# A change to a kernel

A Trainium2 kernel in Tile. Each change is traced through the code before it is run; then its result is given, and at the end why.

## The inputs

From the reference program:

~~~python
D_MODEL = 1024
BATCH = 1
SEQ = 256
DEPTH = 2
N_MEM = 256
DN_HEADS = 4
DN_DK = 128
DN_DV = 128
DN_CONV = 4
DN_CHUNK = 64
SWA_HEADS = 8
SWA_KV_HEADS = 2
SWA_DH = 64
WINDOW = 128
XA_HEADS = 4
XA_DH = 128
D_FF = 2816
N_BRANCH = 3
BRANCH_W = 512
DEEPNORM_ALPHA = (2 * DEPTH) ** 0.25
DEEPNORM_BETA = (8 * DEPTH) ** -0.25
LN_EPS = 1e-5
RMS_EPS = 1e-6
NEG_INF = -1e30
IN_SPLITS = (DN_HEADS * DN_DK, DN_HEADS * DN_DK, DN_HEADS * DN_DV, DN_HEADS, DN_HEADS,
             DN_HEADS * DN_DV, SWA_HEADS * SWA_DH, SWA_KV_HEADS * SWA_DH, SWA_KV_HEADS * SWA_DH,
             XA_HEADS * XA_DH, N_BRANCH * D_MODEL)
D_IN = sum(IN_SPLITS)
VALUE_SEGMENTS = (2, 8)
GROUP_WIDTH = D_MODEL // 4
N_GROUPS = 5
MIX_WIDTH = N_GROUPS * GROUP_WIDTH
POOL_WINDOWS = (2, 4, 8, 16)
POOL_CH = GROUP_WIDTH // len(POOL_WINDOWS)
CONV_WIDTH = 31
SHORT_CONV_WIDTH = 3
DIFF_HEADS = 4
DIFF_HEAD_DIM = GROUP_WIDTH // (2 * DIFF_HEADS)
MEM_HEADS = 4
Q_BLOCK = 128
PEER_HEADS = 8
def setup_inputs(seed=0):
    out = dict(first_inputs(seed))
    for name, value in second_inputs(seed + 1).items():
        if name != "x":
            out[name + "_2"] = value
    return out
def setup_inputs(seed=0):
    import zlib
    import numpy as np
    out = dict(_drawn_inputs(seed))
    spreads = {}
    factors = {'mem': 4.434,
     'mem_ln_g': 8.0,
     'mem_ln_b': 8.0,
     'dn_a_log': 2.8,
     'dn_norm_w': 8.0,
     'swa_sinks': 8.0,
     'w_mem_kv': 3.291,
     'conv_ln_g_2': 5.393,
     'conv_ln_b_2': 5.619,
     'diff_qk_norm_2': 5.92,
     'diff_subln_2': 6.026,
     'mem_norm_2': 4.252,
     'mem_qk_norm_2': 4.002,
     'group_norm_2': 2.775,
     'norm_ffn_2': 7.8}
    for name, (base, spread) in spreads.items():
        noise = np.random.default_rng([zlib.crc32(name.encode()), seed]).standard_normal(out[name].shape)
        drawn = base * np.exp(spread * noise) if base else spread * noise
        out[name] = __import__('jax').numpy.asarray(drawn.astype(out[name].dtype))
    for name, factor in factors.items():
        out[name] = (out[name] * factor).astype(out[name].dtype)
    return out
~~~

## The kernel

This version passes the check below. Parts that the changes do not touch are left out, as marked.

~~~python
import math
from contextlib import ExitStack, contextmanager
import numpy as np
import concourse.bass as bass
import concourse.tile as tile
from concourse import mybir
F32 = mybir.dt.float32
F32R = mybir.dt.float32r
BF = mybir.dt.bfloat16
I32 = mybir.dt.int32
U32 = mybir.dt.uint32
AF = mybir.ActivationFunctionType
# ... lines 13 to 15 left out
P = 128
T = 256
D = 1024
L = 2
NT = T // P
KT = D // P
FF = 2816
NF = FF // P
NEG = -1e30
ALPHA = (2 * L) ** 0.25
LN_EPS = 1e-5
EPS = 1e-6
HEADS = 8
TOPK = 16
NKEYS = 128
PAIRS = ((0, 1, 16, 0), (1, 4, 8, 16), (4, 16, 3, 40))
NPAIRS = 76
ORDER = ("as0 kn_ as1 ds0 ci dp0 cp kt_ ds1 cd cn0 si dg0 dp1 cn1 "
         "ms0 so0 co0 so1 ms1 mp0 pi mp1 co1 mg0 dg1 mg1 po0 po1")
TAG = {"cn": "acc", "co": "acc", "so": "tr", "po": "mm", "dp": "tr", "dg": "tr", "ms": "mm", "mp": "mm", "mg": "tr"}
GROUPS = (3, 1, 4, 2, 0)
RSQRT = (13.313403283195806, -0.9034896865760271, 1.706789710660393, -4.242013564945326, 5.26538938184724)
# ... lines 38 to 43 stand in the diff
SW_PERM = np.concatenate([np.r_[64 * f:64 * f + 64, 64 * (f + 4):64 * (f + 4) + 64] for f in range(4)])
ROWS = [("a_log", 4), ("dt_bias", 4), ("dn_norm", 128), ("sinks", 8), ("pool_scale", 256), ("conv_g", 256),
        ("conv_b", 256), ("qk_norm", 64), ("lam", 128), ("subln", 64), ("mem_qk", 128)]
ROW_AT = {}
_o = 0
for _n, _w in ROWS:
    ROW_AT[_n] = (_o, _w)
    _o += _w
NROW = _o
def _kunits(w, ncol, kper):
    K, N = w.shape
    w = w.reshape(K // (P * kper), kper, P, N // ncol, ncol)
    return np.ascontiguousarray(w.transpose(3, 0, 2, 1, 4)).reshape(N // ncol, K // (P * kper), P, kper * ncol)
def _cols(v):
    return np.moveaxis(v.reshape((-1, P) + v.shape[1:]), 0, 1)
def _layout(a):
    o = {}
    tok = lambda v: np.ascontiguousarray(_cols(v.reshape(T, D)))
    o["x"], o["mem"], o["mem2"] = tok(a["x"]), tok(a["mem"]), tok(a["mem_2"])
    for k in ("1", "2"):
        gu = a[f"ffn{k}_w_gu"].reshape(L, KT, P, 2, NF, P)
        o["gu" + k] = np.ascontiguousarray(gu.transpose(0, 4, 2, 1, 3, 5)).reshape(L, NF, P, KT * 2 * P)
        dn = a[f"ffn{k}_w_down"].reshape(L, NF // 2, 2, P, D)
        o["dn" + k] = np.ascontiguousarray(dn.transpose(0, 1, 3, 2, 4)).reshape(L, NF // 2, P, 2 * D)
# ... lines 68 to 70 left out
    ws = np.concatenate([dk, dq, dv, xq, sq[:, :, SW_PERM], sk], axis=2)
    o["win_t"] = np.stack([_kunits(ws[l][:, :20 * P], 2 * P, KT)[:, 0] for l in range(L)])
    o["win_k"] = np.stack([_kunits(ws[l][:, 20 * P:], P, KT)[0, 0] for l in range(L)])
# ... lines 74 to 77 left out
    o["wmk"] = np.stack([_kunits(wm[l][:, :512], 2 * P, KT)[:, 0] for l in range(L)])
    o["wmv"] = np.stack([_kunits(wm[l][:, 512:], 512, 4)[0] for l in range(L)])
# ... lines 80 to 82 left out
    o["wout"] = np.ascontiguousarray(a["w_out"].reshape(L, 4, 2, P, D).transpose(0, 1, 3, 2, 4)).reshape(L, 4, P, 2 * D)
    w2 = a["w_in_2"]
    cs = np.concatenate([w2[:, :, 256:768], w2[:, :, 1536:2304]], axis=2)
    o["win2_t"] = np.stack([_kunits(cs[l], 2 * P, KT)[:, 0] for l in range(L)])
    dm = np.concatenate([w2[:, :, 768:1536], w2[:, :, 2304:]], axis=2)
    o["win2_s"] = np.stack([_kunits(dm[l], 512, 4) for l in range(L)])
    o["win2_p"] = np.stack([_kunits(w2[l][:, :256], 256, KT)[0, 0] for l in range(L)])
    o["wmem2"] = np.stack([_kunits(a["w_mem_kv_2"][l], 512, 4)[0] for l in range(L)])
    wo = a["w_out_2"].reshape(L, 5, 2, P, D)
    o["wout2"] = np.ascontiguousarray(wo.transpose(0, 1, 3, 2, 4)).reshape(L, 5, P, 2 * D)
    o["wq"] = np.stack([_kunits(a["peer_wq_2"][l], 2 * P, KT)[:, 0] for l in range(L)])
    o["subk"] = np.ascontiguousarray(a["peer_subkeys_2"].transpose(0, 1, 4, 2, 3)).reshape(L, HEADS, P, 2 * NKEYS)
    o["puv"] = np.concatenate([a["peer_u_2"], a["peer_v_2"]], axis=2).reshape(L * NEXP, 2 * D)
# ... lines 96 to 114 left out
    o["ln"] = np.concatenate([np.stack([a["ln_g"], a["ln_b"]], axis=2).reshape(L * 3, 2 * D),
                              np.stack([a["mem_ln_g"], a["mem_ln_b"]]).reshape(1, 2 * D)])
# ... lines 117 to 119 left out
def _constants():
# ... lines 121 to 137 left out
    for g, w in enumerate((2, 4, 8, 16)):
        lo, hi = np.clip(t - w // 2, 0, T), np.clip(t + w // 2, 0, T)
        inside = (t[None, :] >= lo[:, None]) & (t[None, :] < hi[:, None])
        pool[g] = (inside / (hi - lo)[:, None] - np.eye(T)).T
# ... lines 142 to 148 left out
class _Kernel:
# ... lines 150 to 159 left out
    def space(self, name):
        with self.tc.tile_pool(name=name, bufs=1, reuse_waits="tile") as self.work:
# ... lines 162 to 164 left out
    def load(self, src, n, pieces):
        raw = self.ring.tile([P, 2048], F32, tag="raw", name="raw", bufs=3)
        m = n // pieces
# ... lines 168 to 170 left out
    def unit(self, src, k, n, share=0, place=None, parts=2, pieces=1):
        raw = self.load(src, k * n, pieces)
        w, m = ([], []), k * n // parts
        for i in range(parts):
            r = raw[:, i * m:i * m + m]
            hi, lo = ((place or self.in_ring)(c, m) for c in ("hi", "lo"))
            self.nc.scalar.copy(hi, r)
            c = m - m * min(max(share - 8 + 8 * (i + 1) // parts, 0), 8 // parts) * parts // 8
            for engine, a, b in ((self.nc.vector, 0, c), (self.nc.gpsimd, c, m)):
                if a < b:
                    engine.tensor_tensor(lo[:, a:b], r[:, a:b], hi[:, a:b].bitcast(F32), op=OP.subtract)
            for t, out in zip((hi, lo), w):
                out += [t[:, n * j:n * j + n] for j in range(k // parts)] or [t]
        return w
    def in_ring(self, kind, n):
        return self.ring.tile([P, 1024], F32R, tag=kind, name=kind, bufs=4)[:, :n]
    def in_work(self, bufs, kinds=("hi", "lo")):
        def place(kind, n):
            if kind not in kinds:
                return self.in_ring(kind, n)
            return self.work.tile([P, 1024], F32R, tag="hx", name="hx", bufs=bufs)[:, :n]
        return place
    def mm3(self, out, A, B, first, last):
        for n, (i, j) in enumerate(((0, 0), (0, 1), (1, 0))):
            self.nc.tensor.matmul(out, A[i], B[j], start=first and n == 0, stop=last and n == 2)
    def feat(self, out, w, xt, c0):
        for k in range(KT):
            self.mm3(out.rearrange("p (t c) -> p t c", t=NT), [t[k][:, c0:c0 + P] for t in w], [t[:, :, k] for t in xt],
                     k == 0, k == KT - 1)
    def toks(self, outs, w, xt, k0, first, last):
        nk = len(w[0])
        for k in range(nk):
            for tt in range(NT):
                self.mm3(outs[tt], [t[:, tt, k0 + k] for t in xt], [t[k] for t in w],
                         first and k == 0, last and k == nk - 1)
    def toks_first(self, outs, ws, xt):
        for tt in range(NT):
            k0, n = 0, sum(len(w[0]) for w in ws)
            for w in ws:
                for k in range(len(w[0])):
                    self.mm3(outs[tt], [t[:, tt, k0] for t in xt], [t[k] for t in w], k0 == 0, k0 == n - 1)
                    k0 += 1
    def cols_first(self, name, ws, xt):
        out = []
        for tt in range(NT):
            p = self.bank([2, 2 * P], "mm", name)
            for i, w in enumerate(ws):
                for k in range(KT):
                    self.mm3(p[:, i], [t[:, tt, k] for t in xt], [t[k] for t in w], k == 0, k == KT - 1)
# ... lines 220 to 233 left out
    def transposed(self, x, nk, xt, tt, tag="tr", k0=0):
# ... lines 235 to 243 left out
    def norm(self, x, xn, gb, eps):
# ... lines 245 to 252 left out
        for h in range(2):
            sl = slice(512 * h, 512 * h + 512)
            nc.vector.scalar_tensor_tensor(xn[:, sl], x[:, sl], mv[:, 0:1], gb[:, 0, sl], op0=OP.subtract, op1=OP.mult)
            nc.vector.scalar_tensor_tensor(xn[:, sl], xn[:, sl], r, gb[:, 1, sl], op0=OP.mult, op1=OP.add)
    def rms(self, x, xn, g, n, eps=EPS):
# ... lines 258 to 260 left out
        parts = [slice(i, min(i + 512, n)) for i in range(0, n, 512)]
        for i, sl in enumerate(parts):
            nc.scalar.activation(xn[:, sl], x[:, sl], AF.Square, accum_out=ss[:, i:i + 1])
        if len(parts) > 1:
            nc.vector.tensor_add(ss[:, 0:1], ss[:, 0:1], ss[:, 1:2])
        self.rsqrt(r, ss[:, 0:1], 1.0 / n, eps)
        for sl in parts:
            nc.vector.scalar_tensor_tensor(xn[:, sl], x[:, sl], r, g[:, sl], op0=OP.mult, op1=OP.mult)
        return r
    def xt_tiles(self):
        return [self.state.tile([P, NT, KT, P], F32R, tag=f"xt{i}", name=f"xt{i}", bufs=1) for i in range(2)]
# ... lines 272 to 284 left out
        for h in range(nh):
            nc.scalar.activation(s[:, h], s[:, h], AF.Exp, bias=m[:, h:h + 1], accum_out=z[:, h:h + 1])
        if extra is not None:
            nc.vector.tensor_add(z, z, e)
        nc.vector.reciprocal(z, z)
        return z
    def setup(self):
        nc, a = self.nc, self.a
        self.ident = self.const.tile([P, P], F32, name="ident")
        nc.sync.dma_start(self.ident, a["c_ident"])
    def load_small(self, l, n=NROW):
        self.rows = self.work.tile([P, n], F32, name="rows", bufs=1)
        self.bcast(self.rows, self.a["rows"][l, :n], n)
        self.pc = self.work.tile([P, 116], F32, name="pc", bufs=1)
        self.nc.sync.dma_start(self.pc, self.a["pc"][l])
    def ffn(self, l, which, xt, side=(), early=None):
        nc = self.nc
# ... lines 302 to 308 stand in the diff
            s = self.work.tile([P, 2, P], F32, tag="silu", name="silu", bufs=2)
            h = self.work.tile([P, 2, P], F32, tag="hid", name="hid", bufs=2)
            nc.scalar.activation(s, p[:, :, :P], AF.Silu)
            nc.vector.tensor_mul(h, p[:, :, P:], s)
            self.transposed(h.rearrange("p a b -> p (a b)"), 2, ht, tt)
        for f in range(2, NF):
            w = self.unit(gu[l, f], KT, 2 * P)
            p = self.bank([2, T], "mm", "p_gu")
            for j in range(2):
                self.feat(p[:, j], w, xt, j * P)
            s = self.work.tile([P, T], F32, tag="silu", name="silu", bufs=2)
            h = self.work.tile([P, T], F32, tag="hid", name="hid", bufs=2)
            nc.scalar.activation(s, p[:, 0], AF.Silu)
            nc.vector.tensor_mul(h, p[:, 1], s)
            h = h.rearrange("p (t c) -> p t c", t=NT)
            nc.scalar.copy(ht[0][:, :, f], h)
            nc.vector.tensor_tensor(ht[1][:, :, f], h, ht[0][:, :, f].bitcast(F32), op=OP.subtract)
            if side and f % 3 == 2:
# ... lines 327 to 333 stand in the diff
            for j in range(2):
                for tt in tts:
                    for h in hs:
                        r = [t[2 * j + h] if len(t) == 4 else t[j][:, 512 * h:512 * h + 512] for t in w]
                        self.mm3(y[tt][h], [t[:, tt, at(b) + j] for t in lhs(b)], r,
                                 b == 0 and j == 0, b == n - 1 and j == 1)
        m = n - len(places)
        for b in range(m):
            part(b, unit(b), range(NT), range(2))
        last = [(m + i, unit(m + i, place=place, parts=parts)) for i, place in enumerate(places)]
        for tt in range(NT):
            for h in range(2):
                for b, w in last:
                    part(b, w, (tt,), (h,))
    def add_norm(self, l, i, x, y, coef, then=None):
        nc = self.nc
        gb = self.work.tile([P, 2, D], F32, tag="gb", name="gb", bufs=1)
        self.bcast(gb.rearrange("p a b -> p (a b)"), self.a["ln"][3 * l + i], 2 * D)
        xt = self.xt_tiles()
        for tt in range(NT):
# ... lines 354 to 360 left out
            else:
                self.transposed(z, KT, xt, tt)
        return xt
    def x_tile(self, tt):
        return self.state.tile([P, D], F32, tag=f"x{tt}", name=f"x{tt}", bufs=1)
    def mem_side(self, src, norm, row):
        memT = [self.work.tile([P, NT, KT, P], F32R, tag=f"memT{i}", name=f"memT{i}", bufs=1) for i in range(2)]
        gb = self.work.tile([P, 2, D], F32, tag="gb", name="mgb", bufs=1)
        def step(tt):
            if tt == 0:
                if norm == "ln":
                    self.bcast(gb.rearrange("p a b -> p (a b)"), row, 2 * D)
                else:
                    self.bcast(gb[:, 0], row, D)
            m = self.work.tile([P, D], F32, tag="m", name="m", bufs=1)
            self.nc.sync.dma_start(m, src[:, tt])
            if norm == "ln":
                self.norm(m, m, gb, LN_EPS)
            else:
                n = self.work.tile([P, D], F32, tag="mn", name="mn", bufs=1)
                self.rms(m, n, gb[:, 0], D)
                m = n
            self.transposed(m, KT, memT, tt)
        return memT, [lambda tt=tt: step(tt) for tt in range(NT)]
    def mem_kv(self, l, memT, pool):
        nc = self.nc
# ... lines 387 to 400 stand in the diff
        return kT, v
    def mem_kv2(self, l, memT):
# ... lines 403 to 409 stand in the diff
            self.nc.scalar.copy(v[:, tt], p[tt][:, 256:])
        return k, v
    def project(self, l, b, xt, tag="mm"):
        w = self.unit(self.a["win_t"][l, b], KT, 2 * P, LO)
        p = self.bank([2, T], tag, "p_c")
        for j in range(2):
            self.feat(p[:, j], w, xt, j * P)
        return p
    def b2(self, name):
        return self.work.tile([P, 4, P], F32, tag="b2", name=name, bufs=NB2)
    def mixer(self, l, x, xt, merged):
        nc, a, W = self.nc, self.a, self.work
        rows, pc = self.rows, self.pc
        sq = W.tile([P, 12, P], F32, name="sq_c", bufs=1)
        nc.sync.dma_start(sq, a["c_sq"])
        self.tri, self.maskT, self.maskA = (sq[:, j] for j in range(3))
# ... lines 426 to 430 left out
        for c in range(2):
            p = [self.bank([512], "acc", "p_s") for _ in range(NT)]
            self.toks_first([q[:, :324] for q in p], [self.unit(a["win_s"][l, c, kh], 4, 324) for kh in range(2)], xt)
# ... lines 434 to 440 left out
        for b in range(6):
            p = self.project(l, b, xt, "mm")
# ... lines 443 to 463 left out
    def out_proj(self, l, merged):
        mt = self.xt_tiles()
        for tt in range(NT):
            self.transposed(merged[:, tt], KT, mt, tt)
        y = [[self.bank([512], "acc", "p_y") for _ in range(2)] for _ in range(NT)]
        self.down(y, lambda b, **k: self.unit(self.a["wout"][l, b], 2, D, 0, **k), 4, lambda b: mt, lambda b: 2 * b,
                  (None, None, self.in_work(8), self.in_work(8)))
        return y
    def gates(self, l, n, halves, xt):
        nc = self.nc
        out = {}
        for h in halves:
            p = [self.bank([512], "mm", "p_g") for _ in range(NT)]
            for kh in range(2):
                w = self.unit(self.a["win_g"][l, 2 * n + h, kh], 4, 512, LO)
                self.toks(p, w, xt, 4 * kh, kh == 0, kh == 1)
            for tt in range(NT):
                g = out[h, tt] = self.work.tile([P, 512], F32, tag="gate", name="gate", bufs=6)
                nc.scalar.activation(g, p[tt], AF.Tanh, scale=0.5)
        return out
    def branch(self, l, n, halves, o, gates, merged):
        nc = self.nc
        for h in halves:
            w = self.unit(self.a["wbr"][l, n, h], 4, 512, LO)
# ... lines 488 to 496 left out
    def deltanet(self, conv, small, zz, rows):
        nc, W = self.nc, self.work
# ... lines 499 to 529 left out
        for tt in range(NT):
# ... lines 531 to 548 left out
        kb = W.tile([P, NT, H], F32, name="kb", bufs=1)
        nc.vector.tensor_scalar(kb, be, 0.5, None, op0=OP.mult)
# ... lines 551 to 572 left out
        for tt in range(NT):
# ... lines 574 to 580 left out
        for tt in range(NT):
# ... lines 582 to 594 left out
        for tt in range(NT):
# ... lines 596 to 661 left out
        for tt in range(NT):
# ... lines 663 to 679 left out
    def o_tiles(self):
        return [self.work.tile([P, NT, 4, P], F32R, tag=f"oat{i}", name=f"oat{i}", bufs=1) for i in range(2)]
    def cross(self, l, xt):
        nc, W = self.nc, self.work
        kT, v = self.memkv[l]
        qs = []
        for b in range(6, 8):
            q = W.tile([P, 2, T], F32, tag="aq", name="aq", bufs=2)
            nc.scalar.copy(q, self.project(l, b, xt))
# ... lines 689 to 691 left out
        for tt in range(NT):
# ... lines 693 to 699 left out
        for tt, (s, z) in enumerate(soft):
# ... lines 701 to 709 left out
    def probs_T(self, s, blocks, tag="tr"):
        nc = self.nc
        pT = self.work.tile([P, 8, P], F32, tag="pT", name="pT", bufs=1)
# ... lines 713 to 720 left out
    def window(self, l, xt, small, rows):
        nc, W = self.nc, self.work
        sink = rows[:, ROW_AT["sinks"][0]:ROW_AT["sinks"][0] + 8]
        qs = []
        for b in range(8, 10):
            q = W.tile([P, 2, T], F32, tag="aq", name="aq", bufs=2)
            nc.scalar.copy(q, self.project(l, b, xt))
            qs.append(q)
        w = self.unit(self.a["win_k"][l], KT, P, LO)
# ... lines 730 to 736 left out
        def scores(tt, g):
# ... lines 738 to 765 left out
        scores(*steps[0])
        for here, following in zip(steps, steps[1:] + [None]):
            if following:
                scores(*following)
            values(*here)
        return oT
    def first(self):
        nc, a, tc = self.nc, self.a, self.tc
        x = [self.x_tile(tt) for tt in range(NT)]
        xt = self.xt_tiles()
        self.memkv, self.memkv2 = {}, {}
        mems = [(a["mem"], "ln", a["ln"][3 * L])] * 2 + [(a["mem2"], "rms", a["nrm"][2 * L + l]) for l in range(L)]
        with tc.tile_pool(name="kv", bufs=1) as kv:
            for l in range(L):
                for k in range(2):
                    n = 2 * l + k
                    with self.space(f"f{n}"):
                        early = None
                        if n == 0:
                            def start(tt):
                                nc.sync.dma_start(x[tt], a["x"][:, tt])
                                self.transposed(x[tt], KT, xt, tt)
                            start(0)
                            early = lambda: (start(1), self.load_gain(0))
                        memT, side = self.mem_side(*mems[n])
                        y = self.ffn(l, str(k + 1), xt, side, early)
# ... lines 792 to 796 left out
                    if k == 0:
                        with self.space(f"m{l}"):
                            merged = self.work.tile([P, NT, D], F32, name="merged", bufs=1)
# ... lines 800 to 815 left out
    def to_feat(self, x, out, nk, tt, tag="tr"):
# ... lines 817 to 820 left out
    def to_tok(self, x, tt, tag="mm"):
# ... lines 822 to 825 left out
    def group(self, g, y, tt, eps=EPS, tag="mm"):
        if g not in self.cat:
            self.cat[g] = [self.work.tile([P, NT, 2, P], F32R, name=f"cat{g}_{i}", bufs=1) for i in range(2)]
        n = self.work.tile([P, 256], F32, tag="gn" + tag, name="gn", bufs=1 if tag == "mm" else 2)
        self.rms(y, n, self.gn[:, 256 * g:256 * g + 256], 256, eps)
        self.transposed(n, 2, self.cat[g], tt, tag)
    def mix2(self, l, x, xt):
        nc, a, W = self.nc, self.a, self.work
        rows, pc = self.rows, self.pc
        row = lambda n: rows[:, ROW_AT[n][0]:ROW_AT[n][0] + ROW_AT[n][1]]
        self.cat = {}
        self.gn = W.tile([P, 1280], F32, name="gnorm", bufs=1)
        self.bcast(self.gn, a["gnorm"][l], 1280)
        convpw = W.tile([P, 2, 256], F32, name="convpw", bufs=1)
        nc.sync.dma_start(convpw.rearrange("p a b -> p (a b)"), a["convpw"][l])
        poolw = W.tile([P, 2, P], F32, name="poolw", bufs=1)
        nc.sync.dma_start(poolw.rearrange("p a b -> p (a b)"), a["poolw"][l])
        poolc = W.tile([P, 4, NT, T], F32, tag="big", name="poolc", bufs=2)
        nc.sync.dma_start(poolc, a["c_pool"])
# ... lines 845 to 851 stand in the diff
            return p
        S = {}
        stage = lambda f: S.__setitem__(f.__name__, f)
        dq = W.tile([P, 2, T], F32, name="dqT", bufs=1)
        dk = W.tile([P, 2, T], F32, name="dkT", bufs=1)
        dv = W.tile([P, NT, 256], F32, name="dv", bufs=1)
        mq = W.tile([P, 2, T], F32, name="mqT", bufs=1)
        mk = W.tile([P, 2, T], F32, name="mmk", bufs=1)
# ... lines 860 to 866 stand in the diff
                        n = W.tile([P, 256], F32, tag="gntr", name="dn_", bufs=2)
                        self.headnorm(p[tt][:, 256 * i:256 * i + 256].rearrange("p (h c) -> p h c", h=8),
                                      n.rearrange("p (h c) -> p h c", h=8), 8, 32, row("qk_norm")[:, 32 * i:32 * i + 32])
                        self.to_feat(n, t, 2, tt)
                else:
                    nc.scalar.copy(dv[:, tt], p[tt][:, :256])
                    n = W.tile([P, 256], F32, tag="gntr", name="mn_", bufs=2)
                    self.headnorm(p[tt][:, 256:].rearrange("p (h c) -> p h c", h=4),
                                  n.rearrange("p (h c) -> p h c", h=4), 4, 64, row("mem_qk")[:, :64])
                    self.to_feat(n, mq, 2, tt)
        S["as0"], S["as1"] = lambda: attention(0), lambda: attention(1)
        @stage
        def kn_():
            k = self.memkv2[l][0]
            for tt in range(NT):
                self.headnorm(k[:, tt].rearrange("p (h c) -> p h c", h=4), kn[tt].rearrange("p (h c) -> p h c", h=4), 4, 64,
# ... lines 883 to 911 left out
        def cp():
            p = self.bank([2, T], "mm", "p_cv")
            for k0 in range(0, 31, 4):
                dg = W.tile([P, 4, P], F32, tag="dg", name="dg", bufs=2)
                for k in range(k0, min(k0 + 4, 31)):
                    nc.scalar.activation(dg[:, k - k0], self.ident, AF.Copy, scale=pc[:, 79 + k:80 + k])
                    nc.tensor.matmul(p[:, 0], dg[:, k - k0], hp[:, 1, k:k + T], start=k == 0, stop=k == 30)
# ... lines 919 to 939 left out
        sc = W.tile([P, 2, T], F32, name="sc3", bufs=1)
        @stage
        def si():
# ... lines 943 to 947 left out
            for j in range(2):
                at = 110 + 3 * j
                nc.scalar.activation(sc[:, j], sh[:, j], AF.Copy, scale=pc[:, at + 1:at + 2])
                nc.vector.scalar_tensor_tensor(sc[:, j, 1:], sh[:, j, :T - 1], pc[:, at:at + 1], sc[:, j, 1:], op0=OP.mult, op1=OP.add)
                nc.vector.scalar_tensor_tensor(sc[:, j, :T - 1], sh[:, j, 1:], pc[:, at + 2:at + 3], sc[:, j, :T - 1], op0=OP.mult, op1=OP.add)
            nc.vector.tensor_mul(sc, sc, sb)
        pT = W.tile([P, 2, T], F32, name="poolT", bufs=1)
        @stage
        def pi():
            up = W.tile([P, NT, 256], F32, name="up", bufs=1)
            w = self.unit(a["win2_p"][l], KT, 256)
# ... lines 959 to 972 left out
                nc.tensor.matmul(p[:, f * P:(f + 1) * P], pT[:, f, tt * P:(tt + 1) * P], poolw[:, f], start=True, stop=True)
            y = W.tile([P, 256], F32, tag="gf", name="py", bufs=1)
            nc.vector.tensor_tensor(y, p[:, :256], row("pool_scale"), op=OP.mult)
            self.group(0, y, tt, tag=TAG["po"])
        for tt in range(NT):
            S[f"cn{tt}"], S[f"co{tt}"] = lambda tt=tt: conv_norm(tt), lambda tt=tt: conv_out(tt)
            S[f"so{tt}"] = lambda tt=tt: self.group(3, self.to_tok(sc, tt, TAG["so"]), tt, tag=TAG["so"])
            S[f"po{tt}"] = lambda tt=tt: pool_out(tt)
        for f in ORDER.split():
            S.pop(f)()
        assert not S
        y = [[self.bank([512], "acc", "p_y") for _ in range(2)] for _ in range(NT)]
        order = GROUPS
        big = {}
        def place(kind, n):
            if kind not in big:
# ... lines 989 to 995 stand in the diff
        nc, W = self.nc, self.work
        lam_init = 0.8 - 0.6 * math.exp(-0.3 * l)
        lp = row("lam")
        lt = self.small.tile([P, 32], F32, name="lt")
        ls = self.small.tile([P, 2], F32, name="ls")
        lam = self.small.tile([P, 1], F32, name="lam")
        for i in range(2):
            nc.vector.scalar_tensor_tensor(lt, lp[:, 64 * i:64 * i + 32], 1.0, lp[:, 64 * i + 32:64 * i + 64],
                                           op0=OP.mult, op1=OP.mult, accum_out=ls[:, i:i + 1])
        nc.scalar.activation(ls, ls, AF.Exp)
        nc.vector.scalar_tensor_tensor(lam, ls[:, 0:1], lam_init, ls[:, 1:2], op0=OP.add, op1=OP.subtract)
        sub = self.small.tile([P, 64], F32, name="sub")
        nc.vector.tensor_scalar(sub, row("subln"), 1.0 - lam_init, None, op0=OP.mult)
        prob, out = {}, {}
        def scores(tt):
            s = W.tile([P, 8, T], F32, tag="ds", name="ds", bufs=2)
# ... lines 1012 to 1035 left out
        return scores, values, lambda tt: self.group(2, out[tt].rearrange("p h c -> p (h c)"), tt, tag=TAG["dg"])
    def memory(self, l, qT, kT):
        nc, W = self.nc, self.work
        v = self.memkv2[l][1]
        prob, out = {}, {}
        def scores(tt):
# ... lines 1042 to 1048 left out
                nc.scalar.activation(s.rearrange("p (f j) t -> p j f t", j=2)[:, j], ps[j], AF.Copy, scale=0.125)
            prob[tt] = s, self.softmax(s, 4, T)
        def values(tt):
            s, z = prob[tt]
            pT = self.probs_T(s, [(h, kt) for h in range(4) for kt in range(NT)], TAG["mp"])
            p = self.bank([4, 64], TAG["mp"], "p_mo")
            for h in range(4):
                for kt in range(NT):
                    nc.tensor.matmul(p[:, h], pT[:, NT * h + kt], v[:, kt, 64 * h:64 * h + 64], start=kt == 0, stop=kt == 1)
            y = out[tt] = W.tile([P, 4, 64], F32, tag="gy", name="my", bufs=2)
            nc.vector.tensor_tensor(y, p, z.unsqueeze(2).to_broadcast([P, 4, 64]), op=OP.mult)
        return scores, values, lambda tt: self.group(4, out[tt].rearrange("p h c -> p (h c)"), tt, tag=TAG["mg"])
    def rms_xt(self, x, xt, tt):
        n = self.work.tile([P, D], F32, tag="mn", name="xn", bufs=1)
        self.rms(x, n, self.gain, D)
        self.transposed(n, KT, xt, tt)
    def add_rms(self, x, y, xt, tt):
# ... lines 1066 to 1072 stand in the diff
        self.gain = self.state.tile([P, D], F32, tag="gain", name="gain", bufs=1)
        self.bcast(self.gain, self.a["nrm"][i], D)
    def peer(self, l, x, xt, y_in):
        nc, a, W = self.nc, self.a, self.work
        idx = W.tile([P, NT, HEADS, TOPK], U32, name="idx", bufs=1)
# ... lines 1078 to 1084 stand in the diff
            for i in range(2):
                sl = slice(512 * i, 512 * i + 512)
                nc.vector.tensor_tensor(x[tt][:, sl], y_in[tt][i], x[tt][:, sl], op=OP.add)
                nc.vector.tensor_tensor(xg[tt][:, sl], x[tt][:, sl], self.gain[:, sl], op=OP.mult)
                self.transposed(xg[tt][:, sl], KT // 2, xt, tt, k0=i * KT // 2)
                yield
            for i in range(2):
                sl = slice(512 * i, 512 * i + 512)
                t = W.tile([P, 512], F32, tag="sqs", name="sqs", bufs=1)
                nc.scalar.activation(t, x[tt][:, sl], AF.Square, accum_out=ss[:, i:i + 1])
            nc.vector.tensor_add(ss[:, 0:1], ss[:, 0:1], ss[:, 1:2])
            self.rsqrt(r, ss[:, 0:1], 1.0 / D, EPS)
        def top16(v, vo, io):
            nc.vector.max(vo[:, 0:8], v)
            nc.vector.max_index(io[:, 0:8], vo[:, 0:8], v)
            nc.vector.match_replace(v, vo[:, 0:8], v, -3e38)
            nc.vector.max(vo[:, 8:16], v)
            nc.vector.max_index(io[:, 8:16], vo[:, 8:16], v)
# ... lines 1103 to 1114 stand in the diff
        def project(h, t0=0, t1=NT):
            if h not in heads:
                weights(h)
            w, subk, q = heads[h]
            cs = slice(t0 * P, t1 * P)
            p = self.bank([2, T], "mm", "p_q")
            if t1 - t0 == NT:
                for j in range(2):
                    self.feat(p[:, j], w, xt, j * P)
                nc.scalar.copy(q, p)
            else:
                for k in range(KT):
                    self.mm3(p[:, 0], [t[:, t0, k] for t in xt], [t[k] for t in w], k == 0, k == KT - 1)
                qt = W.tile([P, T], F32, tag="qt", name="qt", bufs=1)
                nc.scalar.copy(qt, p[:, 0])
                p = self.bank([4, P], "tr", "p_qT")
                for j in range(2):
# ... lines 1132 to 1138 stand in the diff
            tv = W.tile([P, 2, TOPK], F32, tag="tv", name="tv", bufs=2)
            ti = W.tile([P, 2, TOPK], U32, tag="ti", name="ti", bufs=2)
            for j in range(2):
                top16(sc[:, j], tv[:, j], ti[:, j])
                yield
            c = W.tile([P, NPAIRS], F32, tag="cand", name="cand", bufs=2)
            for a0, a1, w, at in PAIRS:
                nc.vector.tensor_tensor(c[:, at:at + (a1 - a0) * w].rearrange("p (a b) -> p a b", b=w),
                                        tv[:, 0, a0:a1].unsqueeze(2).to_broadcast([P, a1 - a0, w]),
                                        tv[:, 1, :w].unsqueeze(1).to_broadcast([P, a1 - a0, w]), op=OP.add)
            best, ci = small("best"), small("ci", U32)
            top16(c, best, ci)
            yield
            ids = W.tile([P, 2, TOPK], F32, tag="ids", name="ids", bufs=2)
            nc.vector.tensor_copy(ids, ti)
            cf, ai, ab, i1, i2 = small("cf"), small("ai", I32), small("ab"), small("i1"), small("i2")
            nc.vector.tensor_copy(cf, ci)
            nc.vector.tensor_scalar(i1, cf, -11.5, 1.0 / 8.0, op0=OP.add, op1=OP.mult)
            nc.vector.tensor_scalar(i2, cf, -29.0, 1.0 / 3.0, op0=OP.add, op1=OP.mult)
            nc.vector.scalar_tensor_tensor(ai, i1, 0.0, i2, op0=OP.max, op1=OP.max)
            nc.vector.tensor_copy(ab, ai)
            nc.vector.tensor_scalar(i1, ab, 8.0, 8.0, op0=OP.mult, op1=OP.add)
            nc.vector.tensor_scalar(i2, ab, 3.0, 28.0, op0=OP.mult, op1=OP.add)
            nc.vector.scalar_tensor_tensor(i1, ab, 16.0, i1, op0=OP.mult, op1=OP.min)
            nc.vector.tensor_tensor(i1, i1, i2, op=OP.min)
            nc.vector.tensor_tensor(cf, cf, i1, op=OP.subtract)
            yield
            for j, (pos, out) in enumerate(((ab, i1), (cf, i2))):
                e = W.tile([P, TOPK, TOPK], F32, tag="eq", name="eq", bufs=2)
                nc.vector.tensor_tensor(e, pos.unsqueeze(2).to_broadcast([P, TOPK, TOPK]),
                                        self.iota[:, :TOPK].unsqueeze(1).to_broadcast([P, TOPK, TOPK]), op=OP.is_equal)
                nc.vector.tensor_tensor(e, e, ids[:, j].unsqueeze(1).to_broadcast([P, TOPK, TOPK]), op=OP.mult)
                nc.vector.tensor_reduce(out, e, axis=AX.X, op=OP.add)
                if j == 0:
                    yield
            nc.vector.scalar_tensor_tensor(i1, i1, float(NKEYS), i2, op0=OP.mult, op1=OP.add)
            chosen = nc.vector.tensor_scalar(idx[:, tt, h], i1, float(l * NEXP), None, op0=OP.add)
            if not dots:
                dots.append(chosen)
            z = small("pz", k=1)
            m = small("pm", k=1)
            g = gate[:, tt, h]
            nc.vector.tensor_scalar(m, best[:, 0:1], -1.0, None, op0=OP.mult)
            nc.scalar.activation(g, best, AF.Exp, bias=m, accum_out=z)
            nc.vector.reciprocal(z, z)
            nc.vector.tensor_scalar(g, g, z, None, op0=OP.mult)
        y = [[self.bank([512], "acc", "p_y") for _ in range(2)] for _ in range(NT)]
        def expert(tt, h, k):
            n = TOPK * h + k
            if uv:
                r = uv.pop(0)
            elif tt == NT - 1 and n % 11 in (0, 4, 7) and n < (108 if l + 1 < L else 128):
                r = self.ring.tile([P, 2 * D], F32, tag="raw", name="raw", bufs=3)
            else:
                r = W.tile([P, 2 * D], F32, tag="uv", name="uv", bufs=GBUFS)
            nc.gpsimd.indirect_dma_start(out=r, out_offset=None, in_=a["puv"],
                                         in_offset=bass.IndirectOffsetOnAxis(ap=idx[:, tt, h, k:k + 1], axis=0))
            act, wt = [W.tile([P, 1], F32, tag=nm, name=nm, bufs=4) for nm in ("act", "wt")]
            dot = nc.vector.scalar_tensor_tensor(r[:, :D], r[:, :D], 1.0, xg[tt], op0=OP.mult, op1=OP.mult, accum_out=act)
            dots.append(dot)
            beside(dot)
            nc.scalar.activation(wt, act, AF.Gelu, scale=rs[tt])
            nc.scalar.activation(wt, wt, AF.Copy, scale=gate[:, tt, h, k:k + 1])
            dg = W.tile([P, P], F32, tag="dgw", name="dgw", bufs=4)
            nc.scalar.activation(dg, self.ident, AF.Copy, scale=wt)
            for half in range(2):
                nc.tensor.matmul(y[tt][half], dg, r[:, D + 512 * half:D + 512 * half + 512],
                                 start=n == 0, stop=n == HEADS * TOPK - 1)
        def at_once(steps):
# ... lines 1208 to 1219 stand in the diff
            yield from arrive(1)
            if l + 1 < L:
                self.load_gain(l + 1)
            for h in range(2):
                yield
                project(h, 1)
        def ahead(h):
            project(h)
            yield
        todo = [(3, late())]
        for h in range(2, HEADS):
            todo += [(TOPK * h - 22, ahead(h)), (TOPK * h - 14, route(0, h))]
        for h in range(HEADS):
            todo.append((TOPK * (HEADS + h) - 20, route(1, h)))
        todo.sort(key=lambda t: t[0])
        def beside(dot):
            if todo and todo[0][0] <= len(dots) - 2:
                with self.tc.issue_after(dot.ins):
# ... lines 1238 to 1241 left out
        for tt in range(NT):
            for h in range(HEADS):
                for k in range(TOPK):
# ... lines 1245 to 1266 left out
        for tt in range(NT):
# ... lines 1268 to 1277 left out
def kernel(**inputs):
# ... lines 1279 to 1286 left out
    for name, v in host.items():
        arrays[f"in_{name}_dram"] = v
        aps[name] = nc.dram_tensor(f"in_{name}_dram", v.shape, _mybir.dt.from_np(v.dtype), kind="ExternalInput").ap()
    out = nc.dram_tensor("out_0_dram", (1, T, D), _mybir.dt.float32, kind="ExternalOutput").ap()
# ... lines 1291 to 1294 left out
~~~

## The check

Each version is built for the chip and then run in the instruction-level simulator with its race detector on. The run must end, and the outputs must be finite and agree with the reference within bounds. A version can fail by a data race, a semaphore race, a deadlock, NaN or inf, wrong values, a read of memory that it has not written, or a refusal by the build. The simulator fills memory that was never written with NaN and refuses most reads of bytes that still belong to an earlier tile. Tile gives a tile its slot at its first write; tiles of one tag take their slots in the order in which the code first writes them, while other ready work may be reordered; a deadlock over slots is found when the kernel is built.

## Change 1, to the kernel above

~~~diff
--- before.py
+++ after.py
@@ -38,6 +38,7 @@
 NEXP = NKEYS * NKEYS
 GBUFS = 8
 XG_AT = 3
+AHEAD = 400
 NB2 = 17
 LO = 4
 BANKS = {"mm": 2, "acc": 4, "tr": 2}
@@ -302,7 +303,8 @@
         ht = [self.work.tile([P, NT, NF, P], F32R, tag=f"ht{i}", name=f"ht{i}", bufs=1) for i in range(2)]
         gu, dn = self.a["gu" + which], self.a["dn" + which]
         side = list(side)
-        ws = [self.unit(gu[l, f], KT, 2 * P, LO if early else 8, pieces=2 if early else 1) for f in range(2)]
+        ws = [self.unit(gu[l, f], KT, 2 * P, LO if early else 0, None if early else self.in_work(8), pieces=2 if early else 1)
+              for f in range(2)]
         if early:
             early()
         for tt, p in enumerate(self.cols_first("p_gx", ws, xt)):
@@ -327,7 +329,7 @@
                 side.pop(0)()
         y = [[self.bank([512], "acc", "p_y") for _ in range(2)] for _ in range(NT)]
         self.down(y, lambda b, **k: self.unit(dn[l, b], 2, D, **k), NF // 2, lambda b: ht, lambda b: 2 * b,
-                  (self.in_work(6, ("hi",)), self.in_work(6)))
+                  (self.in_work(8, ("hi",)), self.in_work(8)))
         return y
     def down(self, y, unit, n, lhs, at, places=(None, None), parts=2):
         def part(b, w, tts, hs):
@@ -387,14 +389,14 @@
         kT = pool.tile([P, 4, T], F32, tag="mk", name="mk", bufs=1)
         v = pool.tile([P, NT, 512], F32, tag="mv", name="mv", bufs=1)
         for b in range(2):
-            w = self.unit(self.a["wmk"][l, b], KT, 2 * P, LO)
+            w = self.unit(self.a["wmk"][l, b], KT, 2 * P)
             p = self.bank([2, T], "mm", "p_mk")
             for j in range(2):
                 self.feat(p[:, j], w, memT, j * P)
             nc.scalar.copy(kT[:, 2 * b:2 * b + 2], p)
         p = [self.bank([512], "mm", "p_mv") for _ in range(NT)]
         for kh in range(2):
-            w = self.unit(self.a["wmv"][l, kh], 4, 512, LO)
+            w = self.unit(self.a["wmv"][l, kh], 4, 512)
             self.toks(p, w, memT, 4 * kh, kh == 0, kh == 1)
         for tt in range(NT):
             nc.scalar.copy(v[:, tt], p[tt])
@@ -403,7 +405,7 @@
         k, v = [self.state.tile([P, NT, 256], F32, name=f"m{n}2_{l}", bufs=1) for n in "kv"]
         p = [self.bank([512], "mm", "p_mkv") for _ in range(NT)]
         for kh in range(2):
-            w = self.unit(self.a["wmem2"][l, kh], 4, 512, LO)
+            w = self.unit(self.a["wmem2"][l, kh], 4, 512)
             self.toks(p, w, memT, 4 * kh, kh == 0, kh == 1)
         for tt in range(NT):
             self.nc.scalar.copy(k[:, tt], p[tt][:, :256])
@@ -845,7 +847,7 @@
         alibi = W.tile([P, NT, 4, T], F32, tag="big", name="alibi", bufs=2)
         nc.sync.dma_start(alibi, a["c_alibi"])
         def proj(b):
-            w = self.unit(a["win2_t"][l, b], KT, 2 * P, LO)
+            w = self.unit(a["win2_t"][l, b], KT, 2 * P)
             p = self.bank([2, T], "mm", "p_c2")
             for j in range(2):
                 self.feat(p[:, j], w, xt, j * P)
@@ -860,7 +862,7 @@
         kn = [W.tile([P, 256], F32, name=f"kn{tt}", bufs=1) for tt in range(NT)]
         def attention(c):
             p = [self.bank([512], "acc", "p_s2") for _ in range(NT)]
-            self.toks_first(p, [self.unit(a["win2_s"][l, c, kh], 4, 512, 8 if c == 0 else 0) for kh in range(2)], xt)
+            self.toks_first(p, [self.unit(a["win2_s"][l, c, kh], 4, 512) for kh in range(2)], xt)
             for tt in range(NT):
                 if c == 0:
                     for i, t in ((0, dq), (1, dk)):
@@ -989,7 +991,7 @@
                 big[kind] = W.tile([P, 2048], F32R, tag="big", name="hx", bufs=2)
                 return big[kind][:, :n]
             return big[kind][:, n:]
-        self.down(y, lambda b, **k: self.unit(a["wout2"][l, order[b]], 2, D, LO, **k), len(order),
+        self.down(y, lambda b, **k: self.unit(a["wout2"][l, order[b]], 2, D, **k), len(order),
                   lambda b: self.cat[order[b]], lambda b: 0, (None, place))
         return y
     def diff(self, l, qT, kT, v, alibi, row):
@@ -1066,7 +1068,7 @@
         for h in range(2):
             sl = slice(512 * h, 512 * h + 512)
             self.nc.vector.tensor_tensor(x[tt][:, sl], y[tt][h], x[tt][:, sl], op=OP.add)
-        n = self.work.tile([P, D], F32, tag="xo", name="xn", bufs=1)
+        n = self.work.tile([P, 2 * D], F32, tag="uv", name="xn", bufs=GBUFS)[:, :D]
         self.rms(x[tt], n, self.gain, D)
         self.transposed(n, KT, xt, tt)
     def load_gain(self, i):
@@ -1078,7 +1080,13 @@
         gate = W.tile([P, NT, HEADS, TOPK], F32, name="gate2", bufs=1)
         scores, rs = {}, {}
         uv = [W.tile([P, 2 * D], F32, tag="uv", name="uv", bufs=GBUFS) for _ in range(XG_AT)]
-        xg = [W.tile([P, D], F32, name=f"xg{tt}", bufs=1) for tt in range(NT)]
+        xg1 = W.tile([P, D], F32, name="xg1", bufs=1)
+        w0 = {kind: W.tile([P, 2 * D], F32R, name=f"w0{kind}", bufs=1) for kind in ("hi", "lo")}
+        xg = [W.tile([P, D], F32, name="xg0", bufs=1), xg1]
+        parts = {"hi": 0, "lo": 0}
+        def aside(kind, n):
+            parts[kind] += n
+            return w0[kind][:, parts[kind] - n:parts[kind]]
         def arrive(tt):
             ss = self.small.tile([P, 2], F32, tag="rms_s", name="rms_s")
             r = rs[tt] = self.small.tile([P, 1], F32, tag="rms_r", name="rms_r", bufs=NT)
@@ -1103,12 +1111,13 @@
         def scored(tt, h, q, subk):
             p = self.bank([4, P], "tr", "p_sc")
             for j in range(2):
-                nc.tensor.matmul(p[:, j], q[:, j], subk[:, j * NKEYS:(j + 1) * NKEYS], start=True, stop=True)
+                last = nc.tensor.matmul(p[:, j], q[:, j], subk[:, j * NKEYS:(j + 1) * NKEYS], start=True, stop=True)
             sc = scores[tt, h] = W.tile([P, 2, P], F32, tag=f"sc{tt}", name="sc", bufs=(3, HEADS)[tt])
             nc.scalar.activation(sc, p[:, :2], AF.Copy, scale=rs[tt])
+            return last
         heads = {}
         def weights(h):
-            w = self.unit(a["wq"][l, h], KT, 2 * P)
+            w = self.unit(a["wq"][l, h], KT, 2 * P, place=None if h else aside)
             subk = W.tile([P, 2 * NKEYS], F32, tag="subk", name="subk", bufs=2)
             nc.sync.dma_start(subk, a["subk"][l, h])
             heads[h] = w, subk, W.tile([P, 2, T], F32, tag="q", name="q", bufs=2)
@@ -1132,7 +1141,8 @@
                     nc.tensor.transpose(p[:, j], qt[:, j * P:j * P + P], self.ident)
                 nc.scalar.copy(q[:, :, cs], p[:, :2])
             for tt in range(t0, t1):
-                scored(tt, h, q[:, :, tt * P:(tt + 1) * P], subk)
+                last = scored(tt, h, q[:, :, tt * P:(tt + 1) * P], subk)
+            return last
         def route(tt, h):
             small = lambda n, t=F32, k=TOPK: W.tile([P, k], t, tag=n, name=n, bufs=2)
             sc = scores[tt, h]
@@ -1208,12 +1218,14 @@
             for _ in steps:
                 pass
         dots = []
-        weights(0)
-        at_once(arrive(0))
-        project(0, 0, 1)
-        at_once(route(0, 0))
+        with self.tc.high_priority(AHEAD):
+            weights(0)
+            at_once(arrive(0))
+            scores_done = project(0, 0, 1)
+            at_once(route(0, 0))
         weights(1)
-        project(1, 0, 1)
+        with self.tc.issue_after(scores_done.ins):
+            project(1, 0, 1)
         with self.tc.issue_after(dots[0].ins):
             at_once(route(0, 1))
         def late():
~~~

### Trace

1. Hunks in order.
 - `AHEAD = 400`, a scheduling constant.
 - `ffn`: without `early`, the first two gate/up units go to tag `hx` through `in_work(8)` with share 0. With `early` they stay in the ring.
 - End of `ffn`: `in_work(6...)` becomes `in_work(8...)`.
 - `mem_kv`, `mem_kv2`, `proj`, `attention` and the `wout2` `down`: the share argument falls to its default of 0.
 - `add_rms`: the normalised row moves from tag `xo` to a slice of a `uv` slot.
 - `peer`: `xg1`, `w0hi`, `w0lo` and `xg0` are made in that order, with `aside` as the placement function of head 0.
 - `scored` and `project` return the last score matmul; `weights(0)` uses `aside`.
 - The prologue gains `high_priority(AHEAD)` and an `issue_after` on that matmul.

2. Share values. In `unit`, `c = m - m * min(max(share - 8 + 8 * (i + 1) // parts, 0), 8 // parts) * parts // 8`.
 With share 0, parts 2, m 1024: i=0 gives max(-4,0)=0 and c=1024; i=1 gives max(0,0)=0 and c=1024. The pairs are (vector, 0, 1024) and (gpsimd, 1024, 1024), and the second is dropped by `if a < b`.
 With the old share 4, i=1 gives 4, so c=0 and GpSimd did that half. With share 8 both halves were GpSimd's.
 Every byte of `lo` is still written once, by VectorE, from SBUF operands. VectorE may do this subtraction. Both versions compute r - hi, so values do not move. This closes for all the share edits.

3. `hx` in `ffn`. Is 8 enough for two units held together?
 Each unit makes 2 parts of hi and lo, so 4 tiles, and two units make 8. The list `ws` is complete before `cols_first` reads it, so all 8 may be live at once, and bufs is 8. No ninth is asked for before `cols_first`.
 At the tail, `in_work(8, ("hi",))` makes 2 and `in_work(8)` makes 4. These are 6 more allocations, whose slots are freed once the `cols_first` matmuls finish. Those matmuls precede the down matmuls and need nothing from them, so no cycle forms.
 The bufs value of the tag is 8 in every call of one space. For n = 0 only the tail uses the tag.
 The slice is `[:, :n]` with n = 1024. `cols_first` indexes `t[k] for t in w` for k up to 7: each part gives 1024/256 = 4 slices, so there are 8 entries. This closes.

4. Ring traffic in `ffn`. Without `early`, the first two units no longer take hi/lo slots. The raw tag still rotates three deep, with each `load` freed by the copy and the subtraction. Units from f=2 on take hi/lo as before. Nothing waits on the removed uses, since Tile derives the waits from accesses.

5. Space in `ffn`, printed tiles, bytes per partition.
 Work: ht 2 x 22528 = 45056; memT 16384; gb 8192; m 4096; mn 4096 for the rms spaces; silu and hid 4096; hx 32768. Sum 114688.
 Ring: 24576 + 16384 + 16384 = 57344.
 State: xt 16384, x 8192, gain 4096, m2 tiles 8192, sum 36864. The kv pool holds 8192.
 Total 217088, against 208896 before. The Trainium skill's SBUF page gives about 208 KiB, 212992 bytes, after a 16 KiB descriptor scratch, out of 229376 active. So the sum lies between the two figures. How the scratch is set and how pools nest stands in omitted lines (150 to 159, 792 to 815, 1279 to 1294). This stays a real risk of refusal.

6. Space in `peer`.
 idx and gate 2048; uv 65536; xg 8192; w0 16384; sqs 2048; sc 3072 + 8192; subk 2048; q 4096; qt 1024; tv and ti 512; cand about 640; the small tags about 1024; ids 256; eq 2048; act and wt about 256; dgw 2048. Sum about 119424.
 With ring 57344 and state 36864 that makes about 213632, plus ident 512 and iota.
 It is about 1 KiB above 212992 and far below 229376. The dropped `xo` saves 4096 and `w0` adds 16384. The same open quantity decides this one.

7. `aside`. `parts` starts at 0. Calls come as hi 1024, lo 1024, hi 1024, lo 1024. They give columns 0:1024 and then 1024:2048 in each of `w0hi` and `w0lo`, each 2048 wide. No overlap and no overrun.
 `hi` is written by the ScalarE copy and `lo` by the subtraction before any matmul reads them. `aside` is used only for h=0 (`None if h else aside`), so a second call cannot run past the end. Head 0 is projected for token tile 1 later through `late`, and `w0` has bufs 1 with no competing tile, so its data remains. This removes a long hold on the ring rather than adding one.

8. `xg` order. `xg[0]` is named xg0 and `xg[1]` is xg1, and the list is `[xg0, xg1]`. `arrive(tt)` writes `xg[tt]`, so only placement changes.

9. `add_rms`. n is `[:, :D]` of a uv slot. `rms` first writes it by the Square activation, then overwrites it by `scalar_tensor_tensor`, and `transposed` reads it. All 1024 columns are written before they are read, in two pieces of 512.
 Could it take a slot still in use? Slot order is first-write order, so it waits until an earlier `uv` tile has freed its slot. That tile's readers are its own dot and its two matmuls, which do not depend on the norm. The y it adds comes from matmuls of tiles already holding slots. No cycle. The call sites are omitted; the tag and bufs match those in `peer`.

10. Prologue priority. `high_priority` changes only the order among ready work, and dependencies are still tracked. The gathers that use `uv` need idx from `route(0, 0)`, so raising that chain blocks nothing. `weights(0)` takes raw slots ahead of `weights(1)`, as the code order has it.

11. `issue_after(scores_done.ins)`. `project(0, 0, 1)` takes the else branch and then `scored(0, 0, ...)`, whose loop over j binds `last`. The loop over tt in range(0, 1) runs once, so the returned value is bound.
 The edges go to TensorE instructions of `project(1, 0, 1)`, which are later in code order. Does the first project need anything from the second? Its q, qt, subk and banks are all earlier allocations: qt has bufs 1 and the second waits on the first. The edge points the same way, so no cycle. `weights(1)` was called before, so no weight load falls inside the block.
 The other callers of `project` discard the return value.

12. PSUM. No bank, tag or start/stop flag is altered. Score matmuls keep `start=True, stop=True` on disjoint columns, and a bank is read only after both. No new operand puts GpSimd on PSUM.

13. Weighing. The ordering, index and value questions close. The riskiest new access is the pair of `w0` tiles together with the eight-deep `hx`. Their data use closes by `w0[kind][:, parts[kind] - n:parts[kind]]` and by 8 tiles for 8 slots. What remains is capacity: both sums pass the nominal 208 KiB yet stay under the active size, and the reserved share is set in unseen lines. Trading `xo` for a uv slot fits a budget that was being balanced. The forecast is a narrow pass, with a build refusal for space as the alternative.

Verdict before the run: it passes the check (chance of passing: 60 in 100).

### Result

The version was refused by the build.

~~~text
ValueError: Not enough space for pool "f0" with 108 kb per partition, max_allocated=0 in MemoryType.SB. There was 104.21875 kb per partition left
  Pool allocated at kernel.py:162
  line 1304, in kernel: build(tc, aps, out)
  line 1288, in build: with ExitStack() as ctx:
~~~

## Trying a fix

Step 5 named this risk. For `f0`, without `mn`, its tiles make 110592 bytes, the message's 108 kb, against 104.21875. `in_work(8)` set it off; six slots fit, also with `mn`. Step 6's `peer` sum, 119424, likely exceeds its 112.21875 kb too: `w0` needs two `uv` slots' room.

~~~diff
--- before.py
+++ after.py
@@ -37,5 +37,5 @@
 RSQRT = (13.313403283195806, -0.9034896865760271, 1.706789710660393, -4.242013564945326, 5.26538938184724)
 NEXP = NKEYS * NKEYS
-GBUFS = 8
+GBUFS = 6
 XG_AT = 3
 AHEAD = 400
@@ -304,5 +304,6 @@
         gu, dn = self.a["gu" + which], self.a["dn" + which]
         side = list(side)
-        ws = [self.unit(gu[l, f], KT, 2 * P, LO if early else 0, None if early else self.in_work(8), pieces=2 if early else 1)
+        held = (None, None) if early else (self.in_work(6, ("hi",)), self.in_work(6))
+        ws = [self.unit(gu[l, f], KT, 2 * P, LO if early else 0, held[f], pieces=2 if early else 1)
               for f in range(2)]
         if early:
@@ -330,5 +331,5 @@
         y = [[self.bank([512], "acc", "p_y") for _ in range(2)] for _ in range(NT)]
         self.down(y, lambda b, **k: self.unit(dn[l, b], 2, D, **k), NF // 2, lambda b: ht, lambda b: 2 * b,
-                  (self.in_work(8, ("hi",)), self.in_work(8)))
+                  (self.in_work(6, ("hi",)), self.in_work(6)))
         return y
     def down(self, y, unit, n, lhs, at, places=(None, None), parts=2):
~~~

The first two units hold six `hx` tiles and two `lo` ring slots, so `f0` takes 100 kb and the rms spaces 104 kb, under 104.21875. Six `uv` slots bring `peer` to 103040 bytes, or 107136 if a left-out line still uses `xo`, below 114912. Gathers only wait on earlier experts, so fewer slots should form no cycle. Left-out users of `uv` and the new priority order remain the main risks. Chance of passing: 77 in 100.

The patched version passed the check.

The patch cures the fault: the check passes and the peer pools fit. It was not run on a chip. `f0` falls to 100 KiB through the tail alone, as its first two units stay in the ring. The patch gives up one unit's `lo` parts in `hx` and two `uv` slots. "Gathers only wait on earlier experts" is false: they also wait for `idx`. Seven slots would bring the printed peer tiles to 111232 bytes, also below 114912, so whether `GBUFS = 6` was needed rests on left-out lines; no run tested it alone.

## Why change 1 failed

The rule comes from the message: a pool must fit what is left when it is laid out. In `f0`, `early` is set, so the tail's calls alone set the depth of `hx`. Before the change the tail's depth of 6 protected these lines, with 104 KiB even in the `rms` spaces. The same rule applies to the peer space, where no run showed a refusal.

On a chip. The build refuses this version, so no program exists and nothing reaches a chip.

The trace in hindsight. Step 5 had the evidence and step 13 misjudged it. The step's total, 217088 bytes, lies about 4,200 above the usable space of about 208 KiB that the Trainium skill's SBUF page gives, yet step 13 called it "a narrow pass" because it stayed under the active 229376. The same page says the 16 KiB between the two is descriptor scratch, so the lower figure is the limit.

The step also summed an `rms` space. With the ring, state and `kv` tiles (102400), the tiles of `f0` come to exactly 212992, and `ident` adds 512, so the first FFN space already fails on printed tiles.

Step 6's 119424 recounts correctly, and its total is about 800 bytes over the same limit before `ident` and the other small constants. That is likely a second fault, which no run shows. The patched version does not have it: the printed peer sum falls to 103040.

Step 3 was right that 8 tiles fit 8 slots; that settled liveness and not space.

To carry over. When a change deepens a tag's `bufs` or adds or widens tiles in a pool, sum that pool with every enclosing pool for each space that uses it, and compare with the usable size after the 16 KiB descriptor scratch, about 208 KiB on trn2. A printed sum above that is a forecast of refusal.
